# A change to a kernel

A Trainium2 kernel in raw Bass. Each change is traced through the code before it is run; then its result is given, and at the end why.

## The inputs

From the reference program:

~~~python
D_MODEL = 1024
BATCH = 1
SEQ = 512
DEPTH = 1
DEC_BATCH = 8
DEC_SEQ = 1
PAST_LEN = 1024
PAGE_SIZE = 128
H_RET = 8
HD_RET = D_MODEL // 16
RET_CHUNK = 128
RET_THETA = 10000.0
H_NSA = 8
G_NSA = 2
R_NSA = H_NSA // G_NSA
HD_NSA = D_MODEL // 16
CMP_BLK = 64
N_SEL = 16
WINDOW = 512
WIN_QBLK = 128
SEL_QCH = 32
SEL_FORCE = 1.0e4
ROPE_THETA = 500000.0
ROPE_DIMS = HD_NSA // 4
N_MEM = 256
H_MEM = 4
HD_MEM = D_MODEL // 8
PEER_KEYS = 128
PEER_HEADS = 8
PEER_DKEY = 128
PEER_TOPK = 16
PEER_CHUNK = 256
N_EXPERTS = PEER_KEYS * PEER_KEYS
EPS = 1e-6
D_RET = H_RET * HD_RET
D_NSA = H_NSA * HD_NSA
D_MIX = D_RET + D_NSA
D_KV = G_NSA * HD_NSA
D_IN = 4 * D_RET + D_NSA + 6 * D_KV + 3 * H_NSA
kernel_name = 'hymba_retnet_nsa_peer_step'
~~~

The reference program's inputs, by name, type and shape:

~~~text
x_prompt: float32 [1, 512, 1024]
x_sample: float32 [8, 1, 1024]
mem_prompt: float32 [1, 256, 1024]
state_ret: float32 [1, 8, 8, 64, 64]
cache_cmp_k: float32 [1, 80, 2, 128, 64]
cache_cmp_v: float32 [1, 80, 2, 128, 64]
cache_slc_k: float32 [1, 80, 2, 128, 64]
cache_slc_v: float32 [1, 80, 2, 128, 64]
cache_win_k: float32 [1, 8, 2, 512, 64]
cache_win_v: float32 [1, 8, 2, 512, 64]
cache_mem_k: float32 [1, 8, 256, 4, 128]
cache_mem_v: float32 [1, 8, 256, 4, 128]
page_table: int32 [8, 8]
norm_mix_g: float32 [1, 1024]
w_in: float32 [1, 1024, 3352]
ret_gn_g: float32 [1, 512]
cmp_w: float32 [1, 2, 64, 64, 64]
cmp_b: float32 [1, 2, 64]
w_out: float32 [1, 1024, 1024]
norm_mem_g: float32 [1, 1024]
mem_norm_g: float32 [1, 1024]
w_mq: float32 [1, 1024, 512]
w_mk: float32 [1, 1024, 512]
w_mv: float32 [1, 1024, 512]
w_mo: float32 [1, 512, 1024]
norm_ffn_g: float32 [1, 1024]
peer_wq: float32 [1, 1024, 1024]
peer_subkeys: float32 [1, 8, 2, 128, 64]
peer_u: float32 [1, 16384, 1024]
peer_v: float32 [1, 16384, 1024]
norm_final_g: float32 [1024]
~~~

## The kernel

This version passes the check below. Parts that the changes do not touch are left out, as marked.

~~~python
from contextlib import ExitStack
import concourse.bass as bass
from concourse import mybir
ALU = mybir.AluOpType
ACT = mybir.ActivationFunctionType
AX = mybir.AxisListType
F32 = mybir.dt.float32
U32 = mybir.dt.uint32
P = 128
D = 1024
KC = D // P
SEQ = 512
PT = SEQ // P
DB = 8
NT = PT + 1
SAMPLE = PT
H = 8
HD = 64
G = 2
R4 = H // G
CMP = 64
PAST = 1024
PAGES = PAST // P
BG = DB * G
NMEM = 256
HM = 4
HDM = 128
NKEY = 128
TOPK = 16
SLOTS = H * TOPK
D_IN = 4 * 512 + 512 + 6 * P + 3 * H
C_RQ, C_RK, C_RV, C_RG, C_NQ, C_CK, C_CV, C_SK, C_SV, C_WK, C_WV, C_NG = (
    0, 512, 1024, 1536, 2048, 2560, 2688, 2816, 2944, 3072, 3200, 3328)
CHUNKS = [(c, min(512, D_IN - c)) for c in range(0, D_IN, 512)]
EPS = 1e-6
NEG = -1.0e30
RING = 8
TURNS = SLOTS // RING
# ... lines 39 to 44 stand in the diff
STEP_TURNS = ((1, 1), (2, 2), (3, 3), (4, 4), (5, 5), (6, 8), (7, 13), (8, 15), (9, 19), (10, 20), (11, 23),
              (12, 24), (13, 25), (14, 26), (15, 31), (16, 34), (17, 35), (18, 38), (19, 40), (20, 41), (21, 42),
              (22, 43), (23, 44), (24, 45), (25, 50), (26, 51), (27, 52), (28, 57), (29, 58), (30, 61), (31, 69),
              (32, 70))
STEPS_DONE = 99
GELU_A = 0.044715
GELU_B = 0.7978845608028654
def rows_of(t):
    return P if t < PT else DB
class Arena:
    def __init__(self, tensor, at, end):
        self.tensor, self.at, self.end = tensor, at, end
    def take(self, *shape):
        n = 1
        for s in shape:
            n *= s
        a = self.at
        self.at += n
        assert self.at <= self.end, (self.at, self.end)
        v = self.tensor[:, a:a + n]
        names = "abcd"[:len(shape)]
        if len(shape) > 1:
            v = v.rearrange(f"p ({' '.join(names)}) -> p {' '.join(names)}", **dict(zip(names, shape)))
        return v
    def part(self, off, size):
        return Arena(self.tensor, self.at + off, self.at + off + size)
def trunk_kernel(nc, a, c, out):
    with ExitStack() as ctx:
        def sb(name, shape, dt=F32):
            return ctx.enter_context(nc.sbuf_tensor(name, shape, dt))
        def sem(name):
            return ctx.enter_context(nc.semaphore(name))
# ... lines 77 to 81 left out
        sc_cv = scratch("sc_cv", (BG, HD))
        sc_cat = scratch("sc_cat", (2, DB, 512))
        sc_hn = scratch("sc_hn", (DB, D))
        words = 51900
        arena = sb("arena", [P, words])
        base = Arena(arena, 0, words)
        h = base.take(NT, D)
        gain = base.take(3, D)
        MIX, MEM, FFN = range(3)
        eps_col = base.take(1)
        waited = base.take(1)
# ... lines 93 to 100 left out
        cmp_vis = base.take(PT, H)
        cmp_neg = base.take(PT, H)
        own_neg = base.take(256)
        group = base.take(64)
        blk_excl = base.take(16)
        blk_rank = base.take(16)
        page_f = base.take(10)
        row_add = base.take(3)
        iota16 = base.take(16)
        eye8 = base.take(DB, DB)
        mean_sq = base.take(16)
        rstd = base.take(16)
        gn_v = base.take(H)
        gn_r = base.take(H)
# ... lines 115 to 120 stand in the diff
        c_v = base.take(2, HD)
        col = base.take(160)
        blk_idx = sb("blk_idx", [P, 2], U32)
        row_idx = sb("row_idx", [P, BG], U32)
        page_i = sb("page_i", [P, 10], mybir.dt.int32)
        x0 = base.at
        XW = words - x0
        proj = [base.part(t * D_IN, D_IN).take(D_IN) for t in range(NT)]
        cat = base.part(NT * D_IN, NT * D).take(NT, D)
        r2 = NT * D_IN + NT * D
        MIXC = 512 + P + H * P + NT * 128 + NT * 16 + 512
        R2W = XW - r2 - MIXC
        ar = base.part(XW - MIXC, MIXC)
        gn_gain = ar.take(512)
        tri = ar.take(P)
        decay = ar.take(H, P)
        rot_ret = ar.take(NT, 2, 2, 32)
        rot_nsa = ar.take(NT, 2, 8)
        c_vblk = ar.take(512)
        ar = base.part(r2, R2W)
# ... lines 141 to 152 stand in the diff
        nqT = ar.take(H, P)
        kT = ar.take(2, G, SEQ)
        att = ar.take(H, P)
        probs = ar.take(3, SEQ)
        probsT = ar.take(2, SEQ)
# ... lines 158 to 164 stand in the diff
        cpT = ar.take(P)
        W_BANK, RING_AT, AREA2 = 0, KC * D, 2 * KC * D
        AREA2W = r2 - 2 * D - AREA2
        ar = base.part(r2, XW - r2)
        hn3 = ar.take(NT, D)
        s_all = ar.take(2, H * 256)
        s_held = hn3[:, 3:NT, :].rearrange("p t n -> p (t n)")
        skT = ar.take(H, 256)
        mv = ar.take(2, 512)
        mkT = ar.take(HM, NMEM)
        act_p = ar.take(SLOTS)
        act_part = ar.take(16)
        diag = ar.take(len(PE_SLOTS), P)
        coef = ar.take(SLOTS)
# ... lines 179 to 200 left out
        ring = base.part(RING_AT, RING * D).take(RING, D)
        hn_s = base.part(W_BANK, DB * D).take(DB, D)
        ar = base.part(W_BANK, BG * 512)
        key_rows = ar.take(BG, 512)
        val_rows = key_rows
        ar = base.part(W_BANK, BG * 512)
        win_keys = ar.take(BG, 256)
        win_vals = ar.take(BG, 256)
        ar = base.part(W_BANK, BG * 512)
        s_state = ar.take(HD, HD)
        s_prod = ar.take(HD, HD)
        ar = base.part(AREA2, AREA2W)
        q_mask = ar.take(BG, 64)
        own_q = ar.take(BG, 64)
        keyT = ar.take(2, 512)
        cmp_p = ar.take(256)
        ar = base.part(AREA1, AREA1W)
# ... lines 218 to 225 left out
        ar = base.part(W_BANK, KC * D)
        w_mk = ar.take(KC, 512)
        w_mv = ar.take(KC, 512)
# ... lines 229 to 231 left out
        ar = base.part(AREA1, AREA1W)
        mT = ar.take(KC, NMEM)
        mk = ar.take(2, 512)
        ar = base.part(W_BANK, KC * D)
        w_mq2 = ar.take(KC, 512)
        w_mo = ar.take(HM, D)
        w_mq1 = base.part(RING_AT, KC * 512).take(KC, 512)
        mem_piece = base.part(W_BANK, 4 * D).take(4, D)
# ... lines 240 to 245 left out
        front.w_out = front.wq = base.part(RING_AT, KC * D).take(KC, D)
        back.w_out = back.wq = base.part(W_BANK, KC * D).take(KC, D)
        front.w_mq, back.w_mq = w_mq1, w_mq2
        front.hnT = base.part(AREA1, AREA1W).take(KC, front.width)
        catT2 = s_all[:, 1, :].rearrange("p (b k r) -> p b k r", b=2, k=KC)
        front.catT = {t: catT2[:, t % 2] for t in front.tiles}
        ar = base.part(NT * D_IN, 3 * D)
        front.qT_m = ar.take(HM, front.width)
        front.oT_m = ar.take(HM, front.width)
        front.qT_p = base.part(NT * D_IN, 3 * D).take(H, front.width)
        probs_at = s_all[:, 0, :].rearrange("p (x b n) -> p x b n", x=4, b=2)
        front.m_probs, front.m_probsT = probs_at[:, 0], probs_at[:, 1]
        ar = base.part(AREA1, AREA1W)
        back.hnT = ar.take(KC, back.width)
        back.catT = {t: back.hnT[:, :, back.at[t]:back.at[t] + rows_of(t)] for t in back.tiles}
        back.qT_p = Arena(arena, ar.at, ar.end).take(H, back.width)
        back.qT_m = ar.take(HM, back.width)
        back.oT_m = ar.take(HM, back.width)
        back.m_probs = ar.take(2, NMEM)
        back.m_probsT = ar.take(2, NMEM)
        ar = base.part(AREA2, AREA2W)
        qm_mask = ar.take(32, 32)
        own_m = ar.take(32, 32)
        mkT_s = ar.take(2, 512)
        ms_probs = ar.take(NMEM)
        ms_probsT = ar.take(2, 32)
        x_in = sem("x_in")
        consts_in = sem("consts_in")
        eps_set = sem("eps_set")
        mean_ready = sem("mean_ready")
        std_ready = sem("std_ready")
# ... lines 277 to 282 stand in the diff
        rotated = sem("rotated")
# ... lines 284 to 290 stand in the diff
        cmp_done = sem("cmp_done")
        cmp_ready = sem("cmp_ready")
        vblk_in = sem("vblk_in")
        vblk_zero = sem("vblk_zero")
        headT_done = sem("headT_done")
        headT_ready = sem("headT_ready")
        att_done = sem("att_done")
        att_ready = sem("att_ready")
        vz_ready = sem("vz_ready")
        ret_done = sem("ret_done")
        state_ready = sem("state_ready")
        cs_done = sem("cs_done")
        cs_ready = sem("cs_ready")
# ... lines 304 to 323 left out
        scratch_stored = sem("scratch_stored")
# ... lines 325 to 413 left out
        const_loads = [
# ... lines 415 to 417 left out
            (cmp_vis, c["cmp_vis"]), (cmp_neg, c["cmp_neg"]), (rot_ret, c["rot_ret"]), (rot_nsa, c["rot_nsa"]),
# ... lines 419 to 430 left out
        def advance(steps, last):
            while upcoming.setdefault(steps, 0) <= last:
                upcoming[steps] = next(steps)
        upcoming = {}
        block = ctx.enter_context(nc.Block())
        @block.sync
        def _(sp):
            for t in range(NT):
                src = a["x_prompt"][0, t * P:(t + 1) * P, :] if t < PT else a["x_sample"][:, 0, :]
                sp.dma_start(h[0:rows_of(t), t, :], src).then_inc(x_in, 16)
            for i, name in enumerate(("norm_mix_g", "norm_mem_g", "norm_ffn_g")):
                sp.dma_start(gain[:, i, :], a[name].partition_broadcast(P)).then_inc(consts_in, 16)
            for dst, src in const_loads:
# ... lines 444 to 449 stand in the diff
            for t in range(NT):
                sp.wait_ge(rotated, t + 1)
                R = rows_of(t)
                if t < PT:
                    for name, c0 in (("p_cmp_k", C_CK), ("p_cmp_v", C_CV), ("p_slc_k", C_SK), ("p_slc_v", C_SV)):
                        sp.dma_start(out[name][0, 0, t].rearrange("g k d -> k g d"),
                                     proj[t][:, c0:c0 + P].rearrange("p (g d) -> p g d", g=G)
                                     ).then_inc(rows_stored, 16)
                    for name, c0 in (("p_win_k", C_WK), ("p_win_v", C_WV)):
                        sp.dma_start(out[name][0, 0, :, t * P:(t + 1) * P].rearrange("g k d -> k g d"),
                                     proj[t][:, c0:c0 + P].rearrange("p (g d) -> p g d", g=G)
                                     ).then_inc(rows_stored, 16)
                else:
                    for name, c0 in (("s_cmp_k", C_CK), ("s_cmp_v", C_CV), ("s_slc_k", C_SK), ("s_slc_v", C_SV)):
                        sp.dma_start(out[name][0].rearrange("b g x d -> b (g x d)"),
                                     proj[t][0:R, c0:c0 + P]).then_inc(rows_stored, 16)
                    for name, c0 in (("s_win_k", C_WK), ("s_win_v", C_WV)):
                        sp.dma_start(out[name][0, :, :, 511, :], proj[t][0:R, c0:c0 + P].rearrange(
                            "p (g d) -> p g d", g=G)).then_inc(rows_stored, 16)
                    sp.dma_start(sc_heads.rearrange("x b n -> b x n"), proj[t][0:R, 0:5 * 512].rearrange(
                        "p (x n) -> p x n", x=5)).then_inc(rows_stored, 16)
                    sp.dma_start(sc_gates, proj[t][0:R, C_NG:C_NG + 3 * H]).then_inc(rows_stored, 16)
# ... lines 472 to 488 stand in the diff
            sp.wait_ge(vblk_zero, 1)
            cvr = sc_cv.rearrange("(n g k) d -> g n k d", g=G, k=2)
            for hh in range(H):
                sp.dma_start(c_vblk[hh * 8:hh * 8 + 8, hh * HD:(hh + 1) * HD], cvr[hh // R4]).then_inc(vblk_in, 16)
            sp.wait_ge(state_ready, PT)
            sp.dma_start(out["p_state"][0, 0].rearrange("h d e -> d h e"), state[0:HD, :, :]).then_inc(state_stored, 16)
            sp.wait_ge(cat_ready, PT)
            sp.wait_ge(state_stored, 16)
            for t in range(2):
                sp.dma_start(mem_x[:, t, :], a["mem_prompt"][0, t * P:(t + 1) * P, :]).then_inc(mem_in, 16)
            sp.dma_start(memn_gain, a["mem_norm_g"].partition_broadcast(P)).then_inc(mem_in, 16)
            w_out = a["w_out"].rearrange("(k p) n -> p k n", p=P)
            sp.dma_start(front.w_out, w_out).then_inc(w_out_in, 16)
# ... lines 502 to 523 left out
            for i, name in ((S_SK, "s_slc_k"), (S_SV, "s_slc_v")):
                src = out[name][0].rearrange("b g x d -> (b g) x d")
                sp.dma_start(s_rows[0:64, i, :], src.broadcast_to((BG, R4, HD))).then_inc(s_rows_in, 16)
            for i, name in ((S_WK, "s_win_k"), (S_WV, "s_win_v")):
                src = out[name][0].rearrange("b g k d -> (b g) k d")[:, 511:512, :]
                sp.dma_start(s_rows[0:64, i, :], src.broadcast_to((BG, R4, HD))).then_inc(s_rows_in, 16)
# ... lines 530 to 543 left out
            sp.dma_start(cat[0:DB, SAMPLE, :].rearrange("p (x n) -> p x n", x=2),
# ... lines 545 to 548 left out
            sp.wait_ge(out_done, 2 * NT)
            sp.dma_start(back.w_mq, w_mq).then_inc(mq_in, 16)
            sp.dma_start(w_mo, w_mo_rows).then_inc(mo_in, 16)
            for piece, (s, v) in enumerate(((qm_done, 2 * HM), (m_keyT_done, DB), (m_keyT_done, 2 * DB),
# ... lines 553 to 557 left out
            sp.wait_ge(mo_done, 2 * NT)
            sp.dma_start(back.wq, wq).then_inc(wq_in, 16)
            sp.wait_ge(hn_ready, 3 * NT + 2)
            sp.dma_start(sc_hn, hn3[0:DB, SAMPLE, :]).then_inc(scratch_stored, 16)
            sp.wait_ge(scratch_stored, 64)
            sp.wait_ge(qp_done, 2 * H)
            sp.dma_start(hn_s.rearrange("p b d -> p (b d)"), sc_hn.rearrange("b d -> (b d)").partition_broadcast(P)).then_inc(hns_in, 16)
            for t in range(NT):
                R = rows_of(t)
                sp.wait_ge(y_ready, t + 1)
                dst = out["y_prompt"][0, t * P:(t + 1) * P, :] if t < PT else out["y_sample"][:, 0, :]
                sp.dma_start(dst, hn3[0:R, t, :]).then_inc(y_stored, 16)
            sp.wait_ge(rows_stored, ROWS_STORED)
            sp.wait_ge(state_stored, 16)
            sp.wait_ge(s_stored, 16)
            sp.wait_ge(scratch_stored, 64)
            sp.wait_ge(y_stored, 16 * (2 + 4 + NT))
# ... lines 575 to 587 stand in the diff
                    ).then_inc(blk_in[n % 2], 16)
            def gather_pages(dst, name, s):
                src = a[name][0].rearrange("n g (q j) d -> (n g q) (j d)", q=16)
                for bg in range(BG):
                    pool.indirect_dma_start(
                        out=dst[:, bg, :], out_offset=None, in_=src,
                        in_offset=bass.IndirectOffsetOnAxis(ap=row_idx[:, bg:bg + 1], axis=0)).then_inc(s, 16)
            pool.wait_ge(mo_done, 2 * len(front.tiles))
            gather_pages(key_rows, "cache_slc_k", key_in[0])
            def gather(name, idx, k):
                pool.indirect_dma_start(
                    out=ring[:, k, :], out_offset=None, in_=a[name][0],
                    in_offset=bass.IndirectOffsetOnAxis(ap=idx, axis=0)).then_inc(row_in[k], 16)
            def gather_turn(name, t, slot, turn, x, heads_known):
# ... lines 602 to 622 left out
            for t in range(PT):
                for table, name in enumerate(("peer_u", "peer_v")):
                    if t == 0 and table == 0:
                        continue
# ... lines 627 to 631 left out
            pool.wait_ge(routed, H * NT + 1)
            for x, name in enumerate(("peer_u", "peer_v")):
# ... lines 634 to 637 left out
        def _(pe):
# ... lines 639 to 643 left out
                return banks[b]
            def transpose_rows(src, R):
                n = norms[0]
                norms[0] += 1
                pe.wait_ge(hn_ready, n + 1)
                for half in range(2):
                    bank = claim(half)
                    for q in range(4):
                        k = 4 * half + q
                        ins = pe.transpose(bank[:, q * P:q * P + R], src[0:R, k * P:(k + 1) * P], ident[0:R, 0:R])
                    ins.then_inc(hnT_done, 1)
                    freed[half] = (hnT_ready, 2 * n + half + 1)
            pe.wait_ge(consts_in, 16 * (3 + len(const_loads)))
            for t in range(NT):
# ... lines 658 to 664 stand in the diff
                    R = rows_of(t)
# ... lines 666 to 678 stand in the diff
                for q in range(4):
                    j = 4 * m + q
                    rows, w = blkT[:, m % 2, q, 0:R], cmp_w[:, kind, j, :]
                    if kind == 0:
                        ins = pe.matmul(acc_bank[0:HD, 0:R], w, rows, start=(j == 0), stop=(j == 31))
                    else:
                        ins = pe.matmul(acc_bank[0:R, 0:HD], rows, w, start=(j == 0), stop=(j == 31))
# ... lines 686 to 697 stand in the diff
                for m in range(8):
                    bank = claim(m % 2)
                    for q in range(4):
                        j = 4 * m + q
                        ins = pe.transpose(bank[:, q * P:q * P + R], blk_buf[0:R, unit % 2, j * P:(j + 1) * P],
                                           ident[0:R, 0:R])
                    ins.then_inc(blkT_done, 1)
                    freed[m % 2] = (blkT_ready, 8 * unit + m + 1)
                    if m:
                        cmp_products(unit, m - 1)
                cmp_products(unit, 7)
            def att_scores(t, u):
                kind, hh = divmod(u % 16, H)
                b, N = SCORE_BANKS[u % 3], P * (t + 1)
# ... lines 712 to 723 left out
            def att_values(t, u):
                kind, hh = divmod(u % 16, H)
# ... lines 726 to 728 left out
                c0 = (C_SV, C_WV)[kind] + hh // R4 * HD
                pe.wait_ge(pT_ready, u + 1)
                for j in range(t + 1):
                    ins = pe.matmul(banks[b][:, hh * HD:(hh + 1) * HD], probsT[:, u % 2, j * P:(j + 1) * P],
                                    proj[j][:, c0:c0 + HD], start=(j == 0), stop=(j == t))
# ... lines 734 to 736 left out
            for t in range(PT):
                pe.wait_ge(rotated, t + 1)
                heads = [C_RQ + HD * x for x in range(H)] + [C_RK + HD * x for x in range(H)] + \
                        [C_NQ + HD * x for x in range(H)] + [C_SK, C_SK + HD, C_WK, C_WK + HD]
                for m in range(7):
                    bank = claim(m % 2)
                    for q in range(4):
                        c0 = heads[4 * m + q]
                        ins = pe.transpose(bank[0:HD, q * P:(q + 1) * P], proj[t][:, c0:c0 + HD], ident)
# ... lines 746 to 759 left out
                for hh in range(H):
                    keys = c_kT[0:HD, 256:272].rearrange("p (n g k) -> p n g k", g=G, k=2)[:, :, hh // R4, :]
# ... lines 762 to 772 left out
                for hh in range(H):
                    pe.matmul(banks[6][0:HD, hh * HD:(hh + 1) * HD], proj[t][:, C_RK + hh * HD:C_RK + (hh + 1) * HD],
                              vz[:, hh, :], start=True, stop=True)
                pe.wait_ge(att_ready, 2 * t + 2)
                for hh in range(H):
                    ins = pe.matmul(banks[5][:, hh * HD:(hh + 1) * HD], att[:, hh, :],
                                    proj[t][:, C_RV + hh * HD:C_RV + (hh + 1) * HD], start=True, stop=True)
# ... lines 780 to 803 left out
            def output_projection(grp, nth):
                for t in grp.tiles:
                    R = rows_of(t)
                    if t == SAMPLE:
                        pe.wait_ge(s_cat_in, 16)
                    for half in range(2):
                        bank = claim(half)
                        for q in range(4):
                            k = 4 * half + q
                            ins = pe.transpose(bank[:, q * P:q * P + R], cat[0:R, t, k * P:(k + 1) * P], ident[0:R, 0:R])
# ... lines 814 to 817 left out
                    for half in range(2):
# ... lines 819 to 821 left out
                        for k in range(KC):
                            ins = pe.matmul(bank[0:R, :], grp.catT[t][:, k, 0:R],
                                            grp.w_out[:, k, half * 512:(half + 1) * 512],
                                            start=(k == 0), stop=(k == KC - 1))
                        ins.then_inc(out_done, 1)
                        freed[b] = (out_added, n + 1)
            def memory_queries(grp, nth):
                for t in grp.tiles:
                    transpose_rows(hn3[:, t, :], rows_of(t))
                pe.wait_ge(mq_in, 16 * nth)
                pe.wait_ge(hnT_ready, 2 * norms[0])
                for hh in range(HM):
# ... lines 834 to 836 left out
                    for k in range(KC):
                        ins = pe.matmul(bank[:, 0:grp.width], grp.w_mq[:, k, hh * P:(hh + 1) * P], grp.hnT[:, k, :],
                                        start=(k == 0), stop=(k == KC - 1))
# ... lines 840 to 842 left out
            def mem_scores(grp, v):
                t, hh = divmod(v, HM)
# ... lines 845 to 849 left out
            def memory_unit(grp, v, last):
                hh = v % HM
                if not last:
# ... lines 853 to 868 left out
            def memory_output(grp, nth):
                pe.wait_ge(mo_in, 16 * nth)
                for t in grp.tiles:
                    R, at = rows_of(t), grp.at[t]
# ... lines 873 to 882 left out
            def normed_rowsT(grp):
                for t in grp.tiles:
                    transpose_rows(hn3[:, t, :], rows_of(t))
            def expert_query(grp, nth, hh):
# ... lines 887 to 892 left out
                for k in range(KC):
                    ins = pe.matmul(bank[:, 0:grp.width], grp.wq[:, k, hh * P:(hh + 1) * P], grp.hnT[:, k, :],
                                    start=(k == 0), stop=(k == KC - 1))
                ins.then_inc(qp_done, 1)
                freed[b] = (qp_ready, n + 1)
            def key_scores_of(grp, t):
                R, at = rows_of(t), grp.at[t]
# ... lines 900 to 912 left out
            pe.wait_ge(hnT_ready, 2 * (NT + 2))
            pe.wait_ge(memw_in, 32)
            for n in range(4):
                w, t = divmod(n, 2)
                b = (6, 7, 2, 3)[n]
                bank = claim(b)
                for k in range(KC):
                    ins = pe.matmul(bank[:, :], mT[:, k, t * P:(t + 1) * P], (w_mk, w_mv)[w][:, k, :],
                                    start=(k == 0), stop=(k == KC - 1))
# ... lines 922 to 952 left out
            def background():
# ... lines 954 to 979 left out
                for kind, nj in enumerate((8, 4)):
                    nc_ = nj // 4
                    keys, vals = ((key_rows, val_rows), (win_keys, win_vals))[kind]
                    pe.wait_ge(key_in[kind], (16 * BG, 16)[kind])
                    for cc in range(nc_):
                        claim(4 + cc)
                    def key_scores(i, gi):
                        bg, cc = divmod(i, nc_)
                        pe.wait_ge(s_keyT_ready, gi + 1)
                        ins = pe.matmul(banks[4 + cc][0:64, :], q_mask[0:HD, bg, :], keyT[0:HD, gi % 2, :],
                                        start=(bg == 0), stop=(bg == BG - 1))
                        return ins
                    for i in range(BG * nc_):
                        bg, cc = divmod(i, nc_)
                        if i and i % 4 == 0:
                            yield 5 + 3 * kind + i / (BG * nc_)
# ... lines 996 to 1004 left out
                    key_scores(BG * nc_ - 1, gi - 1).then_inc(s_sc_done, 1)
# ... lines 1006 to 1016 left out
                    pe.wait_ge(val_in[kind], (16 * BG, 16)[kind])
                    pe.wait_ge(s_pT_ready, 2 + kind)
                    bank = claim(5)
                    for bg in range(BG):
# ... lines 1021 to 1043 left out
                def mem_key_scores(g):
                    b, pair = divmod(g, 2)
# ... lines 1046 to 1051 left out
                for g in range(2 * DB):
                    b, pair = divmod(g, 2)
# ... lines 1054 to 1058 left out
                    for x in range(2):
                        for m in range(2):
                            c0 = m * 512 + (2 * pair + x) * P
                            ins = pe.transpose(bank[:, x * NMEM + m * P:x * NMEM + (m + 1) * P],
                                               mem_piece[:, b % 4, c0:c0 + P], ident)
# ... lines 1064 to 1078 left out
                for b in range(DB):
# ... lines 1080 to 1083 left out
                    for hh in range(HM):
                        cc = hh * DB + b
                        for m in range(2):
                            c0 = m * 512 + hh * P
                            ins = pe.matmul(bank[:, cc:cc + 1], mem_piece[:, b % 4, c0:c0 + P], ms_probsT[:, m, cc:cc + 1],
# ... lines 1089 to 1104 left out
            def v_rows(t, turn):
                first = V_TURN[t]
                for j, k in enumerate(PE_SLOTS):
# ... lines 1108 to 1141 left out
        def _(act):
# ... lines 1143 to 1156 left out
            def copy_rowsT(dst, c0, R):
                n = copied[0]
                copied[0] += 1
                for half in range(2):
                    act.wait_ge(hnT_done, 2 * n + half + 1)
                    act.activation(dst[:, 4 * half:4 * half + 4, c0:c0 + R],
                                   banks[half][:, :].rearrange("p (k r) -> p k r", k=4)[:, :, 0:R],
                                   ACT.Copy).then_inc(hnT_ready, 1)
            act.wait_ge(x_in, 16 * NT)
            act.wait_ge(eps_set, 1)
            for t in range(NT):
                mean_square(h[0:rows_of(t), t, :], sq_junk)
            for t in range(NT):
                copy_rowsT(hnT, t * P, rows_of(t))
            n = 0
            for c0, w in CHUNKS:
                for t in range(NT):
                    R = rows_of(t)
# ... lines 1175 to 1182 stand in the diff
                                   ACT.Copy).then_inc(blkT_ready, 1)
            for t in range(PT):
                for m in range(7):
                    act.wait_ge(headT_done, 7 * t + m + 1)
                    src = banks[m % 2][0:HD, :].rearrange("p (k r) -> p k r", k=4)
                    if m < 6:
                        dst = (rqT, rkT, nqT)[m // 2][0:HD, 4 * (m % 2):4 * (m % 2) + 4, :]
                    else:
                        dst = kT[0:HD, :, :, t * P:(t + 1) * P].rearrange("p x g r -> p (x g) r")
                    act.activation(dst, src, ACT.Copy, scale=0.125 if m in (4, 5) else 1.0).then_inc(headT_ready, 1)
                if t:
                    act.wait_ge(cat_ready, t)
                act.activation(tanh_rg, proj[t][:, C_RG:C_RG + 512], ACT.Tanh, scale=0.5).then_inc(tanh_ready, 1)
                act.activation(gate, proj[t][:, C_NG:C_NG + 3 * H], ACT.Tanh, scale=0.5).then_inc(tanh_ready, 1)
# ... lines 1197 to 1202 left out
                for u in range(2 * H * t, 2 * H * (t + 1)):
                    kind, hh = divmod(u % 16, H)
# ... lines 1205 to 1211 left out
            def rows_transposed(grp):
                for t in grp.tiles:
                    R = rows_of(t)
# ... lines 1215 to 1219 left out
            def tile_norms(grp, s):
                for t in grp.tiles:
                    mean_square(h[0:rows_of(t), t, :], hn3[:, t, :], s, 2 * (t + 1))
            def memory_queries(grp, nth):
                for t in grp.tiles:
                    copy_rowsT(grp.hnT, grp.at[t], rows_of(t))
# ... lines 1226 to 1230 left out
            def memory_unit(grp, v):
                t, hh = divmod(v, HM)
# ... lines 1233 to 1241 left out
            def normed_rowsT(grp):
                for t in grp.tiles:
                    copy_rowsT(grp.hnT, grp.at[t], rows_of(t))
# ... lines 1245 to 1248 left out
            def key_scores_of(t):
                R = rows_of(t)
# ... lines 1251 to 1295 left out
            def background():
# ... lines 1297 to 1311 left out
                for kind, nj in enumerate((8, 4)):
                    for i in range(BG * nj // 4):
                        if i and i % 4 == 0:
                            yield 5 + 3 * kind + i / (BG * nj // 4)
# ... lines 1316 to 1372 left out
            def v_weights(t, turn):
                for j, k in enumerate(PE_SLOTS):
# ... lines 1375 to 1396 left out
        def _(dve):
# ... lines 1398 to 1411 left out
            dve.memset(eps_col, EPS).then_inc(eps_set, 1)
            for t in range(NT):
                args = (hnT_done, 2 * (t - 1)) if t >= 2 else ()
                normed(hn_buf[:, t % 2, :], h[0:rows_of(t), t, :], gain[:, MIX, :], *args).then_inc(hn_ready, 1)
            order(dve.tensor_copy(page_f, page_i[:, :]))
            ts(blk_idx[:, :], page_f[:, 0:2], 4.0, row_add[:, 0:1], ALU.mult, ALU.add).then_inc(idx_ready, 1)
            for g in range(G):
                ins = ts(row_idx[:, g:BG:G], page_f[:, 2:10], 32.0, row_add[:, 1 + g:2 + g], ALU.mult, ALU.add)
            ins.then_inc(idx_ready, 1)
            def rotate(x1, x2, cos, sin, t4):
                tt(t4[0], x1, cos, ALU.mult)
                tt(t4[1], x2, sin, ALU.mult)
                tt(t4[2], x1, sin, ALU.mult)
# ... lines 1425 to 1452 stand in the diff
                    ins = tt(c_v[:, x, :], bank[:, 0:HD], cmp_bv, ALU.add)
                else:
                    ins = tt(cv_out[0:BG, :], bank[0:BG, 0:HD], cmp_bv[0:BG, :], ALU.add)
                ins.then_inc(cmp_ready, 1)
            def wide(v, R, n=H, m=HD):
                return v.unsqueeze(2).broadcast_to((R, n, m))
            def heads(v, n=H):
                return v.rearrange("p (h d) -> p h d", h=n)
            def group_norm(o, sq, mean, R, n, t):
                order(red(mean, o, AX.X, ALU.add))
                order(ts(mean, mean, 1.0 / HD, None, ALU.mult))
                order(tt(o, o, wide(mean, R, n), ALU.subtract))
                order(tt(sq, o, o, ALU.mult))
# ... lines 1466 to 1475 left out
            for t in range(PT):
                o, sq, x3, x4 = (heads(tmp[:, i, :]) for i in range(4))
                if t:
                    dve.wait_ge(ret_done, t)
                tt(vz, heads(proj[t][:, C_RV:C_RV + 512]), wide(zeta, P), ALU.mult).then_inc(vz_ready, 1)
# ... lines 1481 to 1486 left out
                vis = cmp_vis[:, t, :].unsqueeze(1).broadcast_to((P, H, 8))
                neg = cmp_neg[:, t, :].unsqueeze(1).broadcast_to((P, H, 8))
# ... lines 1489 to 1507 left out
                order(tt(tmp[:, 0, :], tmp[:, 0, :], gn_gain, ALU.mult))
                dve.wait_ge(tanh_ready, 2 * t + 2)
                order(stt(out=tmp[:, 1, :], in0=tanh_rg, scalar=1.0, in1=proj[t][:, C_RG:C_RG + 512],
                          op0=ALU.add, op1=ALU.mult))
                stt(out=cat[:, t, 0:512], in0=tmp[:, 0, :], scalar=0.5, in1=tmp[:, 1, :], op0=ALU.mult, op1=ALU.mult)
                order(ts(gate, gate, 0.5, 0.5, ALU.mult, ALU.add))
                gate3 = gate.rearrange("p (h x) -> p h x", x=3)
                nsa = heads(cat[:, t, 512:1024])
# ... lines 1516 to 1537 left out
            def residual(grp, s, added, bank_of):
                for t in grp.tiles:
                    R = rows_of(t)
# ... lines 1541 to 1545 left out
            def tile_norms(grp, g):
                for t in grp.tiles:
                    normed(hn3[:, t, :], h[0:rows_of(t), t, :], gain[:, g, :]).then_inc(hn_ready, 1)
# ... lines 1549 to 1563 left out
            dve.wait_ge(hnT_done, 2 * (NT + 2))
# ... lines 1565 to 1572 left out
            def background():
# ... lines 1574 to 1577 left out
                tt(q_mask[0:64], own_q[0:64], sqT[0:64, :].unsqueeze(1).broadcast_to((64, BG, 64)), ALU.mult
# ... lines 1579 to 1588 left out
                red(s_small[0:64, 32:48].rearrange("p (i k) -> p i k", k=2),
                    s_small[0:64, 0:32].rearrange("p (i g k) -> p i k g", g=G, k=2), AX.X, ALU.add).then_inc(s_imp, 1)
# ... lines 1591 to 1604 left out
                for kind, nj in enumerate((8, 4)):
# ... lines 1606 to 1608 left out
                    for cc in range(nj // 4):
                        if kind == 0:
                            v = "p (j y x) -> p j y x"
                            ins = tt(s_scores[0:64, cc * 512:(cc + 1) * 512].rearrange(v, j=4, y=16),
                                     banks[4 + cc][0:64, :].rearrange(v, j=4, y=16),
                                     drop_neg[0:64, :].unsqueeze(1).unsqueeze(3).broadcast_to((64, 4, 16, 8)), ALU.add)
# ... lines 1615 to 1635 left out
                q_d = row(S_RQ).unsqueeze(2).broadcast_to((64, HD, HD))
                k_d = row(S_RK).unsqueeze(2).broadcast_to((64, HD, HD))
                v_e = row(S_RV).unsqueeze(1).broadcast_to((64, HD, HD))
# ... lines 1639 to 1652 left out
                y3 = row(S_Y).unsqueeze(1)
                group_norm(y3, row(S_U).unsqueeze(1), col[0:64, 9:10], 64, 1, PT)
# ... lines 1655 to 1665 left out
                for v in range(v0, v0 + HM):
# ... lines 1667 to 1670 left out
                    if v == v0:
                        dve.wait_ge(qm_ready, 2 * HM)
                        dve.wait_ge(own_in, 32)
                        tt(qm_mask.rearrange("p c (h b) -> p c h b", h=HM), own_m.rearrange("p c (h b) -> p c h b", h=HM),
                           back.qT_m[:, :, P:P + DB].unsqueeze(1).broadcast_to((P, 32, HM, DB)), ALU.mult
# ... lines 1676 to 1685 left out
            def route_head(t, head):
                R = rows_of(t)
# ... lines 1688 to 1725 left out
                step(tt(cand[0:R, :].rearrange("p (i j) -> p i j", i=TOPK),
                        top_v[0:R, 0, :].unsqueeze(2).broadcast_to((R, TOPK, TOPK)),
                        top_v[0:R, 1, :].unsqueeze(1).broadcast_to((R, TOPK, TOPK)), ALU.add))
                yield
                yield from best16(head_v.unsqueeze(1), head_i[:, :].unsqueeze(1), cand.unsqueeze(1))
# ... lines 1731 to 1738 left out
                for x in range(2):
                    ins = tt(onehot[0:R, x], ab_f[0:R, x, :].unsqueeze(2).broadcast_to((R, TOPK, TOPK)),
                             iota16[0:R].unsqueeze(1).broadcast_to((R, TOPK, TOPK)), ALU.is_equal)
# ... lines 1742 to 1744 left out
                for x in range(2):
                    ins = tt(onehot[0:R, x], onehot[0:R, x], top_f[0:R, x, :].unsqueeze(1).broadcast_to((R, TOPK, TOPK)),
# ... lines 1747 to 1761 left out
            def gates_shifted(t):
                R = rows_of(t)
                b3 = best_v[0:R, t % 2, :].rearrange("p (h k) -> p h k", h=H)
                tt(heads(best_e[0:R, :]), b3, b3[:, :, 0:1].broadcast_to((R, H, TOPK)), ALU.subtract
                   ).then_inc(best_shift, 1)
            def gates_of(t):
                R = rows_of(t)
# ... lines 1769 to 1781 left out
            def final_norm(t):
                R = rows_of(t)
                normed(hn3[:, t, :], h[0:R, t, :], gain[:, 0, :]).then_inc(y_ready, 1)
            V_SLOTS = [k for k in range(RING) if k not in PE_SLOTS]
            def rows16(t, table, i, route=None, steps=None):
# ... lines 1787 to 1789 left out
                for j, (x, k) in enumerate(mine):
# ... lines 1791 to 1863 left out
            tt(coef_m, eye8, coef[:, 0:DB].unsqueeze(1).broadcast_to((P, DB, DB)), ALU.mult).then_inc(coef_ready, 1)
# ... lines 1865 to 1871 left out
def shape_constants():
# ... lines 1873 to 1885 left out
    c["g_chunk"] = np.broadcast_to(np.exp(lg * P)[None, :], (P, H)).astype(f)
    c["gamma1"] = np.tile(np.exp(lg), DB)[:, None].astype(f)
    tok = np.arange(SEQ).reshape(PT, P)
    blk_end = np.arange(8) * CMP + CMP - 1
# ... lines 1890 to 1899 left out
    c["rot_ret"] = np.stack([cos[:, :, None] * scale, sin[:, :, None] * scale], 2).astype(f)
    cos, sin = table(8, 500000.0)
    c["rot_nsa"] = np.stack([cos, sin], 2).astype(f)
    qs = np.arange(64)
    blk = np.arange(256)
    own = (qs[:, None] // H == blk[None, :] // 32) & (qs[:, None] // R4 % G == blk[None, :] // 2 % G)
    c["own_neg"] = np.where(own, 0.0, NEG).astype(f)
    c["group"] = (qs[:, None] // R4 == qs[None, :] // R4).astype(f)
    c["blk_excl"] = np.broadcast_to(np.where(np.arange(16) == 0, 1e4, 0.0), (64, 16)).astype(f)
    c["blk_rank"] = np.broadcast_to(np.arange(1.0, 17.0), (64, 16)).astype(f)
    p = np.arange(P)
    c["row_add"] = np.stack([p % 4, p % 16, p % 16 + 16], 1).astype(f)
    c["iota16"] = np.broadcast_to(np.arange(16), (P, 16)).astype(f)
    c["eye8"] = np.broadcast_to(np.eye(DB), (P, DB, DB)).astype(f)
    c["own_q"] = np.broadcast_to((np.arange(BG)[:, None] == qs[None, :] // R4)[None], (64, BG, 64)).astype(f)
    c["own_m"] = np.broadcast_to(np.eye(32), (P, 32, 32)).astype(f)
    return {k: np.ascontiguousarray(v) for k, v in c.items()}
_DIRECT = ["x_prompt", "x_sample", "mem_prompt", "state_ret", "cache_cmp_k", "cache_cmp_v", "cache_slc_k",
           "cache_slc_v", "cache_win_k", "cache_win_v", "cache_mem_k", "cache_mem_v", "cmp_w", "peer_subkeys",
           "peer_u", "peer_v", "norm_final_g"]
_LAYER = ["norm_mix_g", "w_in", "w_out", "norm_mem_g", "mem_norm_g", "w_mq", "w_mk", "w_mv", "w_mo", "norm_ffn_g",
          "peer_wq"]
_OUTS = [("y_prompt", (1, SEQ, D)), ("y_sample", (DB, 1, D)), ("p_state", (1, 1, H, HD, HD)),
         ("p_cmp_k", (1, 1, PT, G, P, HD)), ("p_cmp_v", (1, 1, PT, G, P, HD)),
         ("p_slc_k", (1, 1, PT, G, P, HD)), ("p_slc_v", (1, 1, PT, G, P, HD)),
         ("p_win_k", (1, 1, G, 512, HD)), ("p_win_v", (1, 1, G, 512, HD)),
         ("p_mem_k", (1, 1, NMEM, HM, HDM)), ("p_mem_v", (1, 1, NMEM, HM, HDM)),
         ("s_state", (1, DB, H, HD, HD)),
         ("s_cmp_k", (1, DB, G, 1, HD)), ("s_cmp_v", (1, DB, G, 1, HD)),
         ("s_slc_k", (1, DB, G, 1, HD)), ("s_slc_v", (1, DB, G, 1, HD)),
         ("s_win_k", (1, DB, G, 512, HD)), ("s_win_v", (1, DB, G, 512, HD))]
def kernel(**inputs):
# ... lines 1932 to 1944 left out
    consts["gn_gain"] = np.broadcast_to(gn[None, :], (P, 512))
    consts["gn_rows"] = np.tile(gn.reshape(H, HD), (DB, 1))
    consts["cmp_bv"] = np.broadcast_to(np.asarray(inputs["cmp_b"])[0, 1][None, :], (P, HD))
# ... lines 1948 to 1964 left out
~~~

## The check

Each version is built for the chip and then run in the instruction-level simulator with its race detector on. The run must end, and the outputs must be finite and agree with the reference within bounds. A version can fail by a data race, a semaphore race, a deadlock, NaN or inf, wrong values, a read of memory that it has not written, or a refusal by the build. The simulator fills memory that was never written with NaN and refuses most reads of bytes that still belong to an earlier tile.

## Change 1, to the kernel above

~~~diff
--- before.py
+++ after.py
@@ -39,6 +39,7 @@
 ROWS = 2 * SLOTS
 PE_SLOTS = (1, 4, 7)
 V_TURN = [(2 * t + 1) * TURNS for t in range(PT)]
+CMP_UNITS = [(0, 0), (0, 1), (1, 0), (1, 1), (0, 2), (1, 2)]
 SCORE_BANKS = (0, 1, 7)
 ROUTE_STEPS = 16
 VALUES_AT = 5
@@ -115,6 +116,7 @@
         neg_max = base.take(16)
         exp_sum = base.take(2, H)
         gate = base.take(3 * H)
+        cv_out = base.take(HD)
         gate_w = base.take(H)
         drop_neg = base.take(16)
         c_kT = base.take(272)
@@ -141,12 +143,13 @@
         hnT = ar.take(KC, 520)
         hn_buf = ar.take(2, D)
         w_buf = ar.take(2, KC, 512)
+        w_last = ar.take(KC, CHUNKS[-1][1])
         sq_junk = cat[:, 0, :]
-        ar = base.part(r2, R2W)
-        blk_buf = ar.take(2, CMP * HD)
-        cmp_w = ar.take(2, 32, HD)
+        rot_t = cat[:, 0, :].rearrange("p (i n) -> p i n", i=4)
+        blk_buf = w_buf.rearrange("p i k n -> p i (k n)")
+        cmp_w = cat[:, 1:NT, :].rearrange("p t n -> p (t n)").rearrange("p (i m e) -> p i m e", i=2, m=32)
+        ar = base.part(r2 + KC * 520, 2 * D)
         blkT = ar.take(2, 4, P)
-        cv_out = ar.take(HD)
         ar = base.part(r2, R2W)
         rqT = ar.take(H, P)
         rkT = ar.take(H, P)
@@ -158,7 +161,6 @@
         state = ar.take(H, HD)
         vz = ar.take(H, HD)
         tmp = ar.take(4, 512)
-        rot_t = tmp
         tanh_rg = ar.take(512)
         cs_buf = ar.take(64)
         cp_buf = ar.take(64)
@@ -277,6 +279,7 @@
         hn_ready = sem("hn_ready")
         hnT_done = sem("hnT_done")
         hnT_ready = sem("hnT_ready")
+        w_last_in = sem("w_last_in")
         w_in_loaded = [sem("w_in_even"), sem("w_in_odd")]
         proj_done = sem("proj_done")
         proj_ready = sem("proj_ready")
@@ -284,7 +287,7 @@
         rows_stored = sem("rows_stored")
         idx_ready = sem("idx_ready")
         blk_in = [sem("blk_even"), sem("blk_odd")]
-        own_blk_in = sem("own_blk_in")
+        own_blk_in = [sem("own_key_blk_in"), sem("own_value_blk_in")]
         cmpw_in = sem("cmpw_in")
         blkT_done = sem("blkT_done")
         blkT_ready = sem("blkT_ready")
@@ -444,6 +447,13 @@
                 sp.dma_start(dst[:], src).then_inc(consts_in, 16)
             w_in = a["w_in"].rearrange("(k p) n -> p k n", p=P)
             for i, (c0, n) in enumerate(CHUNKS):
+                if i == 2:
+                    sp.dma_start(w_last, w_in[:, :, CHUNKS[-1][0]:D_IN]).then_inc(w_last_in, 16)
+                    for kind in range(2):
+                        sp.dma_start(cmp_w[:, kind, :, :], a["cmp_w"][0, kind].rearrange(
+                            "j d e -> (j d) e").rearrange("(m q) e -> q m e", q=P)).then_inc(cmpw_in, 16)
+                if i == len(CHUNKS) - 1:
+                    continue
                 if i >= 2:
                     sp.wait_ge(proj_done, NT * (i - 1))
                 sp.dma_start(w_buf[:, i % 2, :, 0:n], w_in[:, :, c0:c0 + n]).then_inc(w_in_loaded[i % 2], 16)
@@ -472,17 +482,12 @@
             ROWS_STORED = 16 * (PT * 6 + 8)
             for name, src in (("s_win_k", "cache_win_k"), ("s_win_v", "cache_win_v")):
                 sp.dma_start(out[name][0, :, :, 0:511, :], a[src][0, :, :, 1:512, :]).then_inc(y_stored, 16)
-            sp.wait_ge(proj_done, NT * len(CHUNKS))
-            for i in range(2):
-                sp.dma_start(cmp_w[:, i, :, :], a["cmp_w"][0, i].rearrange("j d e -> (j d) e").rearrange(
-                    "(m q) e -> q m e", q=P)).then_inc(cmpw_in, 16)
             sp.wait_ge(rows_stored, ROWS_STORED)
             for i, name in enumerate(("p_cmp_k", "p_cmp_v")):
-                n = 3 * i + 2
-                if n >= 2:
-                    sp.wait_ge(blkT_done, 8 * (n - 1))
+                n = 4 + i
+                sp.wait_ge(blkT_done, 8 * (n - 1))
                 sp.dma_start(blk_buf[0:BG, n % 2, :], out[name][0, 0].rearrange(
-                    "n g (k j) d -> (n g k) (j d)", k=2)).then_inc(own_blk_in, 16)
+                    "n g (k j) d -> (n g k) (j d)", k=2)).then_inc(own_blk_in[i], 16)
             sp.wait_ge(cmp_ready, 6)
             sp.dma_start(sc_cv, cv_out[0:BG, :]).then_inc(scratch_stored, 16)
             sp.wait_ge(scratch_stored, 16)
@@ -575,13 +580,14 @@
         @block.gpsimd
         def _(pool):
             pool.wait_ge(idx_ready, 2)
-            pool.wait_ge(proj_done, NT * len(CHUNKS))
             for i, name in enumerate(("cache_cmp_k", "cache_cmp_v")):
                 src = a[name][0].rearrange("n g (k j) d -> (n g k) (j d)", k=2)
                 for x in range(2):
-                    n = 3 * i + x
+                    n = 2 * i + x
                     if n >= 2:
                         pool.wait_ge(blkT_done, 8 * (n - 1))
+                    else:
+                        pool.wait_ge(proj_done, NT * (len(CHUNKS) - 2 + n))
                     pool.indirect_dma_start(
                         out=blk_buf[:, n % 2, :], out_offset=None, in_=src,
                         in_offset=bass.IndirectOffsetOnAxis(ap=blk_idx[:, x:x + 1], axis=0)
@@ -658,7 +664,8 @@
                 transpose_rows(hn_buf[:, t % 2, :], rows_of(t))
             n = 0
             for i, (c0, w) in enumerate(CHUNKS):
-                pe.wait_ge(w_in_loaded[i % 2], 16 * (i // 2 + 1))
+                last = i == len(CHUNKS) - 1
+                pe.wait_ge(w_last_in if last else w_in_loaded[i % 2], 16 if last else 16 * (i // 2 + 1))
                 for t in range(NT):
                     if i == 0:
                         pe.wait_ge(hnT_ready, 2 * (t + 1))
@@ -666,13 +673,14 @@
                     b = 2 + n % 4
                     bank = claim(b)
                     for k in range(KC):
-                        ins = pe.matmul(bank[0:R, 0:w], hnT[:, k, t * P:t * P + R], w_buf[:, i % 2, k, 0:w],
+                        ins = pe.matmul(bank[0:R, 0:w], hnT[:, k, t * P:t * P + R],
+                                        w_last[:, k, :] if last else w_buf[:, i % 2, k, 0:w],
                                         start=(k == 0), stop=(k == KC - 1))
                     ins.then_inc(proj_done, 1)
                     n += 1
                     freed[b] = (proj_ready, n)
             def cmp_products(unit, m):
-                kind, x = divmod(unit, 3)
+                kind, x = CMP_UNITS[unit]
                 R = P if x < 2 else BG
                 pe.wait_ge(blkT_ready, 8 * unit + m + 1)
                 acc_bank = banks[4 + unit % 2]
@@ -686,12 +694,12 @@
                 if m == 7:
                     ins.then_inc(cmp_done, 1)
                     freed[4 + unit % 2] = (cmp_ready, unit + 1)
-            for unit in range(6):
-                R = P if unit % 3 < 2 else BG
-                if unit % 3 == 2:
-                    pe.wait_ge(own_blk_in, 16 * (unit // 3 + 1))
+            for unit, (kind, x) in enumerate(CMP_UNITS):
+                R = P if x < 2 else BG
+                if x == 2:
+                    pe.wait_ge(own_blk_in[kind], 16)
                 else:
-                    pe.wait_ge(blk_in[unit % 2], 16 * (1 + (unit >= 3)))
+                    pe.wait_ge(blk_in[unit % 2], 16 * (unit // 2 + 1))
                 if unit == 0:
                     pe.wait_ge(cmpw_in, 32)
                 claim(4 + unit % 2)
@@ -1175,8 +1183,8 @@
                     act.wait_ge(proj_done, n + 1)
                     act.activation(proj[t][0:R, c0:c0 + w], banks[2 + n % 4][0:R, 0:w], ACT.Copy).then_inc(proj_ready, 1)
                     n += 1
-            for unit in range(6):
-                R = P if unit % 3 < 2 else BG
+            for unit, (kind, x) in enumerate(CMP_UNITS):
+                R = P if x < 2 else BG
                 for m in range(8):
                     act.wait_ge(blkT_done, 8 * unit + m + 1)
                     act.activation(blkT[:, m % 2, :, 0:R], banks[m % 2][:, :].rearrange("p (k r) -> p k r", k=4)[:, :, 0:R],
@@ -1425,28 +1433,32 @@
                 order(tt(t4[3], x2, cos, ALU.mult))
                 tt(x1, t4[0], t4[1], ALU.subtract)
                 return tt(x2, t4[2], t4[3], ALU.add)
-            dve.wait_ge(proj_ready, NT * len(CHUNKS))
-            for t in range(NT):
-                R = rows_of(t)
-                x = proj[t][0:R, 0:1024].rearrange("p (s h d) -> p s h d", s=2, h=H)
-                tab = [rot_ret[0:R, t, i].unsqueeze(2).broadcast_to((R, 2, H, 32)) for i in range(2)]
-                tv = [rot_t[0:R, i, :].rearrange("p (s h d) -> p s h d", s=2, h=H) for i in range(4)]
-                order(rotate(x[:, :, :, 0:32], x[:, :, :, 32:64], tab[0], tab[1], tv))
-                x = proj[t][0:R, C_NQ:C_NQ + 512].rearrange("p (h d) -> p h d", h=H)
-                tab = [rot_nsa[0:R, t, i].unsqueeze(1).broadcast_to((R, H, 8)) for i in range(2)]
-                tv = [rot_t[0:R, i, 0:64].rearrange("p (h d) -> p h d", h=H) for i in range(4)]
-                order(rotate(x[:, :, 0:8], x[:, :, 8:16], tab[0], tab[1], tv))
-                x = proj[t][0:R, C_CK:C_CK + 768].rearrange("p (y z g d) -> p y z g d", y=3, z=2, g=G)[:, :, 0]
-                tab = [rot_nsa[0:R, t, i].unsqueeze(1).unsqueeze(1).broadcast_to((R, 3, G, 8)) for i in range(2)]
-                tv = [rot_t[0:R, i, 0:48].rearrange("p (y g d) -> p y g d", y=3, g=G) for i in range(4)]
-                rotate(x[:, :, :, 0:8], x[:, :, :, 8:16], tab[0], tab[1], tv).then_inc(rotated, 1)
-                dve.wait_ge(rotated, t + 1)
+            for part, chunk in (("rq", 0), ("rk", 1), ("nq", 4), ("kv", len(CHUNKS) - 1)):
+                for t in range(NT):
+                    R = rows_of(t)
+                    dve.wait_ge(proj_ready, NT * chunk + t + 1)
+                    if part in ("rq", "rk"):
+                        c0, which = (C_RQ, 0) if part == "rq" else (C_RK, 1)
+                        x = proj[t][0:R, c0:c0 + 512].rearrange("p (h d) -> p h d", h=H)
+                        tab = [rot_ret[0:R, t, i, which].unsqueeze(1).broadcast_to((R, H, 32)) for i in range(2)]
+                        tv = [rot_t[0:R, i, :].rearrange("p (h d) -> p h d", h=H) for i in range(4)]
+                        order(rotate(x[:, :, 0:32], x[:, :, 32:64], tab[0], tab[1], tv))
+                    elif part == "nq":
+                        x = proj[t][0:R, C_NQ:C_NQ + 512].rearrange("p (h d) -> p h d", h=H)
+                        tab = [rot_nsa[0:R, t, i].unsqueeze(1).broadcast_to((R, H, 8)) for i in range(2)]
+                        tv = [rot_t[0:R, i, 0:64].rearrange("p (h d) -> p h d", h=H) for i in range(4)]
+                        order(rotate(x[:, :, 0:8], x[:, :, 8:16], tab[0], tab[1], tv))
+                    else:
+                        x = proj[t][0:R, C_CK:C_CK + 768].rearrange("p (y z g d) -> p y z g d", y=3, z=2, g=G)[:, :, 0]
+                        tab = [rot_nsa[0:R, t, i].unsqueeze(1).unsqueeze(1).broadcast_to((R, 3, G, 8)) for i in range(2)]
+                        tv = [rot_t[0:R, i, 0:48].rearrange("p (y g d) -> p y g d", y=3, g=G) for i in range(4)]
+                        rotate(x[:, :, :, 0:8], x[:, :, :, 8:16], tab[0], tab[1], tv).then_inc(rotated, 1)
+                        dve.wait_ge(rotated, t + 1)
             dve.memset(c_vblk[0:64, :], 0.0).then_inc(vblk_zero, 1)
-            for unit in range(6):
+            for unit, (kind, x) in enumerate(CMP_UNITS):
                 dve.wait_ge(cmp_done, unit + 1)
                 bank = banks[4 + unit % 2]
-                x = unit % 3
-                if unit < 3:
+                if kind == 0:
                     R = P if x < 2 else BG
                     ins = ts(c_kT[0:HD, x * P:x * P + R], bank[0:HD, 0:R], cmp_bk[0:HD, :], None, ALU.add)
                 elif x < 2:
~~~

### Trace

1. Hunks in order.
 - `CMP_UNITS` is added: unit order (0,0),(0,1),(1,0),(1,1),(0,2),(1,2).
 - `cv_out` moves to `base` (64 words).
 - Layout: `w_last` is added. `rot_t` becomes `cat[:, 0, :]` in four parts, `blk_buf` becomes a view of `w_buf`, `cmp_w` becomes `cat[:, 1:NT]`, and `blkT` moves onto `hn_buf`.
 - The old `rot_t = tmp` goes.
 - Semaphores: `w_last_in` is added and `own_blk_in` becomes a pair.
 - SP: at `i == 2` it loads `w_last` and `cmp_w`, and the last chunk is skipped in the ring. The later `cmp_w` load goes, with its `proj_done` wait. Own blocks get `n = 4 + i`.
 - Pool: the full `proj_done` wait becomes one per gather.
 - PE: last chunk from `w_last`, and new unit order and waits.
 - ACT: new unit order.
 - DVE: rotation split by chunk, and new unit order.

2. Shapes. `D_IN` = 2048+512+768+24 = 3352, so there are 7 chunks: six of 512 and a last of 280 at column 3072. `w_last` is 8×280 = 2240 words. `w_buf` per slot is 8×512 = 4096 = `CMP*HD`, so the `blk_buf` view fits. `cat[:, 1:5]` is 4096 words = 2×32×64, so `cmp_w` fits with e = 64. `cat[:, 0]` in four parts gives 256 each.

3. Space. The first layout in R2W is 4160+2048+8192+2240 = 16640 words, against 14400 before. `r2` = 16760+5120 = 21880, MIXC = 512+128+1024+640+80+512 = 2896. The printed `base` takes are 8194+1197+64 = 9455, so R2W is 51900−9455−24776 = 17669 less whatever lines 93 to 100 take. That leaves 1029 words (4116 bytes) for those lines. The names printed elsewhere that must live there (`ident` 128, `cmp_bv` 64, `cmp_bk`, `zeta` and similar) are a few hundred words, but the lines are left out. The later layouts shrink by 64 words through `cv_out`, and their remaining takes are also left out. No overflow shows.

4. Weight ring. Chunks 0, 2, 4 use slot 0 and 1, 3, 5 use slot 1. Load i=2 waits `proj_done` 5, i=4 waits 15, i=5 waits 20 (chunks 0 to 3 finished). PE waits 16, 32, 48 per parity. The i=6 pass hits `continue` before any wait. PE at i=6 waits `w_last_in` 16, its only increment. The operand `w_last[:, k, :]` is 280 wide, as is `bank[0:R, 0:w]`. `w_last` lies at r2+14400 and no earlier printed writer touches it. Closed.

5. Do the gathers overwrite weights still in use? Pool n=0 writes slot 0 after `NT * (len(CHUNKS) - 2 + n)` = 25, so chunks 0 to 4 are done, and chunk 4 is slot 0's last reader. n=1 waits 30, so chunk 5 is done. Those matmuls themselves waited for the weight DMAs, so the new writes also follow the old ones. n=2 waits `blkT_done` 8 (unit 0 read), n=3 waits 16 (unit 1 read). Closed.

6. Block counts. Pool increments `blk_in[0]` for n=0, 2 and `blk_in[1]` for n=1, 3. PE units 0 to 3 wait 16, 16, 32, 32. Sources agree: n = 2i+x gives (key,0), (key,1), (value,0), (value,1), which is `CMP_UNITS[0:4]`. Own block i=0 goes to slot 0 after 8×3 = 24 (unit 2 read). i=1 goes to slot 1 after 32 (unit 3 read). Units 4 and 5 wait `own_blk_in[0]` and `[1]` at 16, each with one producer. Closed.

7. Can SP and PE block each other? SP reaches the own blocks after `rows_stored`, which needs `rotated`, which needs only projections. PE units 2 and 3 need `cmp_ready` 1 and 2 from DVE, which follows the rotations. DVE rotation waits only for ACT's `proj_ready`, plus its own ordering. `cmp_w` is issued before the i=2 wait, so `cmpw_in` 32 does not depend on PE. No cycle.

8. `cmp_w` in `cat[:, 1:]`: who else writes it? `sq_junk` and `rot_t` are row 0 only. The printed DVE writes `cat[:, t, 0:512]` come after DVE has waited `cmp_done` 6, which PE raises on the last product. The loads have no earlier user of those rows. Closed by `dve.wait_ge(cmp_done, unit + 1)`.

9. Does `rot_t` collide with ACT's `sq_junk`, now in the same row? ACT finishes its `mean_square` calls before `copy_rowsT` and before the first `proj_ready`. The Trainium skill's PSUM page says the ScalarE queue is strict FIFO and that an engine-attached update fires on completion. DVE's first write to `rot_t` follows `dve.wait_ge(proj_ready, 1)`. Closed.

10. Rotation. Part rq, t=0 waits 1; rk waits 5+t+1; nq waits 20+t+1; kv waits 30+t+1. Columns 0–511, 512–1023 and 2048–2559 are exactly chunks 0, 1 and 4. kv covers 2560–3327, chunks 5 and 6; 31 implies all of chunk 5 and tile 0 of chunk 6. The tables: `rot_ret[.., t, i, which]` is 32 wide, broadcast over 8 heads; formerly index 2 of that table ran over s = q, k, so `which` 0/1 matches. Temporaries: 8×32 = 256 = one part; 64 and 48 fit. ACT's concurrent `proj` writes are to other columns or tiles.

11. Same-engine hazards. The VectorE page warns that its DRAIN does not make a read-after-write safe without a semaphore. Inside `rotate` the four products end in `order(...)`, and each rq, rk and nq rotation is wrapped in `order`. The kv one ends with `rotated` and `dve.wait_ge(rotated, t + 1)`. So reuse of the temporaries is fenced as the unchanged helper fences it; the body of `order` is left out.

12. Are the tables loaded before the earlier rotation? PE waits `consts_in` 16×(3+len) before its first transpose, and `proj_ready` descends from it. That closes it without the unseen DVE lines.

13. Early readers of `proj`. SP's row stores and PE's head transposes wait `rotated` t+1, raised after kv of tile t, behind all rq, rk and nq passes. Gate columns 3328–3351 lie in chunk 6, covered by 30+t+1. Closed.

14. `blkT` over `hn_buf`: words 4160–5184 of the region. ACT's first write follows `blkT_done` 1, raised by PE after its `hn_buf` transposes, and PE completes matmuls in program order. `hnT` below it is not touched. Between units, PE issues products m−2 before transpose m, so the two `blkT` slots turn over safely.

15. Attention buffers over `blk_buf`. `rqT` and `kT` are written by ACT after `headT_done`, behind unit 5's products on PE. `vz` and `tmp` are written by DVE after `cmp_done` 6. All `blk_buf` reads precede these.

16. PSUM. Units alternate banks 4 and 5; claim waits `proj_ready` first, then, from unit 2 on, `cmp_ready` unit-1. DVE's branch uses `kind` and `x`: unit 4 writes `c_kT` columns 256–271, unit 5 writes `cv_out[0:16]`. SP reads `cv_out` after `cmp_ready` 6. Closed.

17. Forecast. No fault followed from any step. The riskiest new access is the gather into `w_buf` while the last projections run; `pool.wait_ge(proj_done, NT * (len(CHUNKS) - 2 + n))` closes it, since the last chunk reads `w_last`. The residual doubt is the space sum with its unseen takes. The version is expected to pass.

Verdict before the run: it passes the check (chance of passing: 88 in 100).

### Result

The version passed the check.

## Why change 1 passed

A near version failed with a data race:

~~~text
RaceCondition: Single-core race (core 0)
WRITE(arena) without proper synchronization with prior op READ(arena) that updates scratch_stored to 16, but this WRITE only waited on scratch_stored >= 0. The prior op is SDMA packets on HWDGE queue of SP (qSPDynamicHW) engines 0,1,2,3,4,5,6,7,8,9,10,11,12,13,14,15 (#74 on engine 0).
Prior Instruction I-141 :  SP DMACopy wait:S[cmp_ready]>=6 out=[dt.float32@sc_cv_set:[[64, 16], [1, 64]]] in=[dt.float32@arena_set+36737:[[51900, 16], [1, 64]]] queue=qSPDynamicHW mode=Copy oob_is_err=True cce_op=AluOpType.bypass single_packet=False ant_dge_precooked=True  update:S[scratch_stored]+=16
[cut]
~~~

From that version to this one:

~~~diff
--- before.py
+++ after.py
@@ -117,4 +117,5 @@
         exp_sum = base.take(2, H)
         gate = base.take(3 * H)
+        cv_out = base.take(HD)
         gate_w = base.take(H)
         drop_neg = base.take(16)
@@ -150,5 +151,4 @@
         ar = base.part(r2 + KC * 520, 2 * D)
         blkT = ar.take(2, 4, P)
-        cv_out = ar.take(HD)
         ar = base.part(r2, R2W)
         rqT = ar.take(H, P)
~~~

The easiest place to break was `cv_out`. SP reads it by DMA in `sp.dma_start(sc_cv, cv_out[0:BG, :])`, issued after `cmp_ready` 6, and the read is known finished only at `scratch_stored` 16. The passing version puts it in `base`, with `cv_out = base.take(HD)`. `Arena.take` advances `at`, so no later layout covers those words.

In the near version `cv_out` followed `blkT`, at r2 + 4160 + 1024 = r2 + 5184. The attention layout restarts at r2: `rqT`, `rkT`, `nqT` end at 3072, `kT` at 5120, and `att` takes 5120 to 6144, so it covered `cv_out`.

The message names the SP DMA's read as the prior access, and a write that "only waited on scratch_stored >= 0". The write was likely to `att`; the message is cut before naming it, and the lines writing `att` are left out. The rule comes from the message: a write must be ordered after a DMA's read, as a wait on that DMA's semaphore does. The DMA page likewise makes the completion semaphore the ordering an author has.

The other moves hold. The first two gathers into the old weight slots wait `proj_done` 25 and 30, the next two wait `blkT_done` 8 and 16, and the last chunk reads `w_last`.

On a chip. No chip run of this version is shown, and a pass in the simulator leaves that open.

The trace in hindsight. The forecast was right. Step 5 closed the gathers correctly, but the `cv_out` risk was never tested. Step 16 says "SP reads `cv_out` after `cmp_ready` 6. Closed.", which orders the read after its producer but asks nothing about a later writer.

Step 15 is false in "Attention buffers over `blk_buf`. `rqT` and `kT`": `blk_buf` spans r2 + 6208 to 14400, while `rqT` is 0 to 1024 and `kT` 3072 to 5120. It skips `att`, the buffer that mattered.

Step 3's space doubt is settled by the pass. The message's 36737 also gives x0 = 36737 − 27064 = 9673 in the near version, so the unseen base takes are 9673 − 9391 = 282 words; here 17387 − 16640 = 747 words remain. Steps 3 and 11 rested partly on left-out lines. Step 1 is also loose in saying that the full `proj_done` wait becomes one per gather: only the gathers with n = 0 and 1 have one, as step 5 reads it.

To carry over. When a change overlays buffers that are reused by a later phase, follow each DMA's source to the next layout covering the same words and check that its writer is ordered after that DMA's read, by its own wait for that DMA's semaphore or through other waits that follow from it, for example, or that the source lies where no layout returns.
